# A change to a kernel

A Trainium2 kernel in Tile. Each change is traced through the code before it is run; then its result is given, and at the end why.

## The inputs

From the reference program:

~~~python
D_MODEL = 1024
BATCH = 1
SEQ = 1024
DEPTH = 1
HEAD_DIM = 64
SB_HEADS = 8
SB_WIDTH = SB_HEADS * HEAD_DIM
CONV_GROUPS = 4
CONV_WIDTH_CH = CONV_GROUPS * HEAD_DIM
MEM_HEADS = 4
MEM_WIDTH = MEM_HEADS * HEAD_DIM
MIX_WIDTH = SB_WIDTH + CONV_WIDTH_CH + MEM_WIDTH
N_MEM = 256
CONV_K = 3
SB_BLOCK = 128
EPS = 1e-6
SPLIT_POINTS = [
    SB_WIDTH,
    2 * SB_WIDTH,
    3 * SB_WIDTH,
    3 * SB_WIDTH + CONV_WIDTH_CH,
    3 * SB_WIDTH + 2 * CONV_WIDTH_CH,
    3 * SB_WIDTH + 3 * CONV_WIDTH_CH,
    3 * SB_WIDTH + 3 * CONV_WIDTH_CH + MEM_WIDTH,
]
PROJ_WIDTH = 3 * SB_WIDTH + 3 * CONV_WIDTH_CH + MEM_WIDTH + MIX_WIDTH
kernel_name = "hymba_sbattn_shortconv_memxattn"
_first_inputs = setup_inputs
_narrow_inputs = setup_inputs
~~~

The reference program's inputs, by name, type and shape:

~~~text
x: float32 [1, 1024, 1024]
mem: float32 [1, 256, 1024]
g_in: float32 [1, 1024]
w_in: float32 [1, 1024, 3584]
conv_w: float32 [1, 3, 256]
conv_b: float32 [1, 256]
g_mem: float32 [1, 1024]
w_mem_kv: float32 [1, 1024, 512]
g_sb_out: float32 [1, 512]
g_conv_out: float32 [1, 256]
g_mem_out: float32 [1, 256]
w_out: float32 [1, 1024, 1024]
g_final: float32 [1024]
~~~

## The kernel

This version passes the check below.

~~~python
from contextlib import ExitStack
from itertools import chain
import concourse.bass as bass
import concourse.tile as tile
from concourse import mybir
from concourse._compat import with_exitstack
F32 = mybir.dt.float32
F32R = mybir.dt.float32r
BF16 = mybir.dt.bfloat16
AF = mybir.ActivationFunctionType
ALU = mybir.AluOpType
AX = mybir.AxisListType
P = 128
T = 1024
D = 1024
KC = D // P
TB = T // P
NMEM = 256
EPS = 1e-6
QSCALE = 0.125
RATIO = (1.87, 1.87, 1.87, 1.87, 1.66, 1.66, 1.4, 1.4, 1.4, 1.4, 2.5, 2.5)
H = 512
@with_exitstack
def hymba_kernel(ctx, tc, xT, xr, wp, wv, memT, memr, wmem, cols, eye, wout, gfin, out):
    nc = tc.nc
    PSUM = bass.MemoryType.PSUM
    const = ctx.enter_context(tc.tile_pool(name="const", bufs=1))
    xpool = ctx.enter_context(tc.tile_pool(name="xpool", bufs=16))
    wring = ctx.enter_context(tc.tile_pool(name="wring", bufs=2))
    stg = ctx.enter_context(tc.tile_pool(name="stg", bufs=3))
    vyp = ctx.enter_context(tc.tile_pool(name="vyp", bufs=1))
    ps_pj = ctx.enter_context(tc.tile_pool(name="ps_pj", bufs=2, space=PSUM))
    ps_z = ctx.enter_context(tc.tile_pool(name="ps_z", bufs=1, space=PSUM))
    ps_tr = ctx.enter_context(tc.tile_pool(name="ps_tr", bufs=1, space=PSUM))
    ps_av = ctx.enter_context(tc.tile_pool(name="ps_av", bufs=1, space=PSUM))
    uid = [0]
    def nm(s):
        uid[0] += 1
        return f"{s}_{uid[0]}"
    def pj_tile():
        return ps_pj.tile([P, 2 * H], F32, tag="pj", name=nm("pj"))
    def z_tile():
        return ps_z.tile([P, 2 * H], F32, tag="z", name=nm("z"))
    def tr_tile():
        return ps_tr.tile([P, H], F32, tag="tr", name=nm("tr"))
    def av_tile():
        return ps_av.tile([P, H], F32, tag="av", name=nm("av"))
    def stage(shape=None, dt=F32):
        return stg.tile(shape or [P, T], dt, tag="stg", name=nm("stg"))
    def slot(n, shape, dt, name):
        return vyp.tile(shape, dt, tag=f"s{n}", name=nm(name))
    def f(ap):
        return ap.bitcast(F32)
    col = const.tile([P, 32], F32, name="col")
    gin = lambda k: col[:, k : k + 1]
    gmem = lambda k: col[:, 8 + k : 9 + k]
    gout = lambda c: col[:, 16 + c : 17 + c]
    cw = lambda cc, i: col[:, 24 + 3 * cc + i : 25 + 3 * cc + i]
    cb = lambda cc: col[:, 30 + cc : 31 + cc]
    M = const.tile([P, T], BF16, name="mask")
    ident = const.tile([P, P], F32, name="ident")
    nhalf = const.tile([P, 8], F32, name="nhalf")
    nc.vector.memset(nhalf, -0.5)
    ones = const.tile([P, 2], F32R, name="ones")
    onesf = const.tile([P, 2], F32, name="onesf")
    nc.vector.memset(onesf, 1.0)
    nc.vector.tensor_copy(ones, onesf)
    rstd = const.tile([P, TB], F32, name="rstd")
    rq = const.tile([P, TB], F32, name="rq")
    nrq = const.tile([P, TB], F32, name="nrq")
    rb = const.tile([P, T], F32, name="rb")
    rstdm = const.tile([P, 2], F32, name="rstdm")
    rg = const.tile([P, 3, TB], F32, name="rg")
    sums = const.tile([P, TB], F32, name="sums")
    sumsm = const.tile([P, 2], F32, name="sumsm")
    gsum = [const.tile([P, TB], F32, name=f"gsum{g}") for g in range(3)]
    def inv_rms(dst, src, width, n):
        nc.vector.tensor_scalar(dst, src, 1.0 / n, EPS, op0=ALU.mult, op1=ALU.add)
        nc.gpsimd.tensor_tensor(dst, dst, nhalf[:, 0:width], op=ALU.pow)
    def load_w(src, shape):
        hi = wring.tile(shape, F32R, tag="whi", name=nm("whi"))
        lo = wring.tile(shape, F32R, tag="wlo", name=nm("wlo"))
        raw = wring.tile(shape, F32, tag="wraw", name=nm("wraw"), bufs=1)
        nc.sync.dma_start(out=raw, in_=src)
        nc.scalar.copy(hi, raw)
        nc.gpsimd.tensor_tensor(lo, raw, f(hi), op=ALU.subtract)
        return hi, lo
    def row_stats(j):
        xs = xsp.tile([P, T], F32, tag="xs", name=nm("xs"))
        nc.sync.dma_start(out=xs, in_=xr[j])
        nc.scalar.activation(xs, xs, AF.Square, accum_out=sums[:, j : j + 1])
    xh, xl = [], []
    vps = []
    for _ in range(2):
        t = pj_tile()
        vps += [t[:, 0:H], t[:, H : 2 * H]]
    t = z_tile()
    vps += [t[:, 0:H], t[:, H : 2 * H]]
    vps += [tr_tile(), av_tile()]
    nc.sync.dma_start(out=col, in_=cols)
    start = ExitStack()
    xsp = start.enter_context(tc.tile_pool(name="xsp", bufs=6))
    wsp = start.enter_context(tc.tile_pool(name="wsp", bufs=3))
    xrows = []
    for k in range(KC):
        h = xpool.tile([P, T], F32R, tag="X", name=nm("xh"))
        l = xpool.tile([P, T], F32R, tag="X", name=nm("xl"))
        xs = xsp.tile([P, T], F32, tag="xs", name=nm("xs"))
        nc.sync.dma_start(out=xs, in_=xT[k])
        ws, wh, wl = (wsp.tile([P, H], d, tag=t, name=nm(t))
                      for t, d in (("ws", F32), ("wsh", F32R), ("wsl", F32R)))
        nc.sync.dma_start(out=ws, in_=wv[k])
        nc.scalar.copy(wh, ws)
        nc.gpsimd.tensor_tensor(wl, ws, f(wh), op=ALU.subtract)
        nc.scalar.activation(h, xs, AF.Copy, scale=gin(k))
        nc.vector.scalar_tensor_tensor(l, xs, gin(k), f(h), op0=ALU.mult, op1=ALU.subtract)
        xh.append(h)
        xl.append(l)
        passes = [(a, j) for a in range(3) for j in range(TB)]
        if k == KC - 1:
            passes = [(a, j) for j in range(TB) for a in range(3)]
        for a, j in passes:
            xx, ww = ((h, wh), (h, wl), (l, wh))[a]
            nc.tensor.matmul(vps[j], lhsT=xx[:, j * P : (j + 1) * P], rhs=ww,
                             start=(k == 0 and a == 0), stop=(k == KC - 1 and a == 2))
        if k:
            row_stats(k - 1)
    nc.sync.dma_start(out=ident, in_=eye)
    row_stats(KC - 1)
    inv_rms(rstd, sums, TB, D)
    nc.vector.tensor_scalar(rq, rstd, QSCALE, None, op0=ALU.mult)
    nc.vector.tensor_scalar(nrq, rstd, -QSCALE, None, op0=ALU.mult)
    vh = [[None, None] for _ in range(4)]
    for p in range(4):
        for hf in range(2):
            vh[p][hf] = slot(2 * p + hf, [P, 4, 2, P], F32R, "vh")
    for j in range(TB):
        v3 = vps[j].rearrange("p (h d) -> p h d", d=64)
        for p in range(4):
            dst = vh[p][j // 4][:, j % 4]
            src = v3[:, 2 * p : 2 * p + 2, :]
            nc.scalar.activation(dst[:, :, 0:64], src, AF.Copy, scale=rstd[:, j : j + 1])
            nc.vector.scalar_tensor_tensor(dst[:, :, 64:128], src, rstd[:, j : j + 1],
                                           f(dst[:, :, 0:64]), op0=ALU.mult, op1=ALU.subtract)
    rps = z_tile()
    for j in range(TB):
        nc.tensor.matmul(rps[:, j * P : (j + 1) * P],
                         lhsT=rstd[:, j : j + 1].broadcast_to([P, P]), rhs=ident,
                         start=True, stop=True)
    nc.scalar.copy(rb, rps)
    queue = []
    ready = []
    def prefetch():
        if queue:
            src, shape = queue.pop(0)
            ready.append(load_w(src, shape))
    def next_w():
        if not ready:
            prefetch()
        w = ready.pop(0)
        prefetch()
        return w
    def proj():
        wh, wl = next_w()
        ps = pj_tile()
        for k in range(KC):
            for a, (ww, xx) in enumerate(((wh, xh), (wh, xl), (wl, xh))):
                for hf in range(2):
                    nc.tensor.matmul(ps[:, hf * H : (hf + 1) * H], lhsT=ww[:, k, :],
                                     rhs=xx[k][:, hf * H : (hf + 1) * H],
                                     start=(k == 0 and a == 0), stop=(k == KC - 1 and a == 2))
            yield 1.3
        return ps
    start.close()
    nc.vector.memset(M, 0.0)
    nc.vector.tensor_copy(M[:, 1 : P + 1], ident)
    attn = ExitStack()
    qkp = attn.enter_context(tc.tile_pool(name="qkp", bufs=2))
    stack = attn.enter_context(tc.tile_pool(name="stack", bufs=2))
    sgp = attn.enter_context(tc.tile_pool(name="sgp", bufs=2))
    fp = attn.enter_context(tc.tile_pool(name="fp", bufs=2))
    wtp = attn.enter_context(tc.tile_pool(name="wtp", bufs=2))
    small = attn.enter_context(tc.tile_pool(name="small", bufs=4))
    def head_stacks(dst, src, a):
        top, bot = slice(0, 64), slice(64, 128)
        hs, ls = (top, bot) if a == 0 else (bot, top)
        nc.scalar.copy(dst[hs], src[hs])
        nc.vector.tensor_tensor(dst[ls], src[hs], f(dst[hs]), op=ALU.subtract)
    def q_stacks(qf, a):
        q = stack.tile([P, T], F32R, tag="q", name=nm("q"))
        qs = stack.tile([P, T], F32R, tag="qs", name=nm("qs"))
        head_stacks(q, qf, a)
        nc.sync.dma_start(out=f(qs[0:64]), in_=f(q[64:128]))
        nc.sync.dma_start(out=f(qs[64:128]), in_=f(q[0:64]))
        return q, qs
    def evac_rb(ps, dst=None):
        s = stage() if dst is None else dst
        nc.vector.tensor_tensor(s, ps, rb, op=ALU.mult)
        return s
    def transposed(blocks):
        n0 = P if blocks[0] is None else 0
        tr = tr_tile()
        for i, blk in enumerate(blocks):
            if blk is not None:
                nc.tensor.transpose(tr[:, i * P : (i + 1) * P], blk, ident)
        wh = wtp.tile([P, H], F32R, tag="wth", name=nm("wth"))
        wl = wtp.tile([P, H], F32R, tag="wtl", name=nm("wtl"))
        if n0:
            nc.gpsimd.memset(f(wh[:, 0:P]), 0.0)
            nc.gpsimd.memset(f(wl[:, 0:P]), 0.0)
        nc.scalar.copy(wh[:, n0:], tr[:, n0:])
        nc.vector.tensor_tensor(wl[:, n0:], tr[:, n0:], f(wh[:, n0:]), op=ALU.subtract)
        return wh, wl
    def values(av, w2, lhs, first, last):
        for j2 in range(2):
            for a, w in enumerate(w2):
                nc.tensor.matmul(av[:, 0:256], lhsT=lhs[j2], rhs=w[:, 256 * j2 : 256 * j2 + 256],
                                 start=(first and j2 == 0 and a == 0), stop=(last and j2 == 1 and a == 1))
    def put_y(y, av, a, t0):
        own, oth = (slice(0, 64), slice(64, 128)) if a == 0 else (slice(64, 128), slice(0, 64))
        tmp = small.tile([P, 256], F32, tag="avt", name=nm("avt"), bufs=2)
        nc.scalar.copy(tmp[own], av[oth, 0:256])
        for b in range(2):
            c = slice(P - b * P, 2 * P - b * P)
            nc.vector.tensor_tensor(y[own, t0 + b * P : t0 + (b + 1) * P], av[own, c], tmp[own, c],
                                    op=ALU.add)
    def interleave(first, second):
        ta, tb = sum(c for c, _ in first), sum(c for c, _ in second)
        ia = ib = 0
        ca = cb_ = 0.0
        while ia < len(first) or ib < len(second):
            if ib >= len(second) or (ia < len(first) and ca * tb <= cb_ * ta):
                ca += first[ia][0]
                yield first[ia]
                ia += 1
            else:
                cb_ += second[ib][0]
                yield second[ib]
                ib += 1
    def sb_scores(st, sp, b):
        n, j0, i = T - 256 * sp, 256 * sp, 2 * sp + b
        lo = P * b
        z = z_tile()
        m0 = lo if n > 256 else 0
        for s, qq in enumerate((st["q"], st["qs"])):
            for c0, c1 in ((m0, min(n, H)), (H, n)):
                if c1 > c0:
                    nc.tensor.matmul(z[:, c0:c1], lhsT=qq[:, i * P : (i + 1) * P],
                                     rhs=st["k"][:, j0 + c0 : j0 + c1], start=(s == 0), stop=(s == 1))
        F = fp.tile([P, T], F32, tag="F", name=nm("F"))
        sg = sgp.tile([P, T - 256 * (sp % 2)], F32, tag=f"sg{sp % 2}", name=nm("sg"))
        nc.gpsimd.memset(F[:, lo : lo + 1], 0.0)
        nc.scalar.activation(F[:, lo + 1 : n], z[:, lo : n - 1], AF.Sigmoid, scale=nrq[:, i : i + 1])
        nc.scalar.activation(sg[:, lo:n], z[:, lo:n], AF.Sigmoid, scale=rq[:, i : i + 1])
        nc.vector.tensor_tensor_scan(F[:, lo:n], F[:, lo:n], M[:, 0 : n - lo], 0.0, ALU.mult, ALU.max)
        nc.vector.tensor_tensor(sg[:, lo:n], sg[:, lo:n], F[:, lo:n], op=ALU.mult)
        st["sg", sp, b] = sg
    def sb_apply_steps(st, sp, p, a):
        nblk = TB - 2 * sp
        ng = nblk // 2
        def tr_step(g):
            sg0, sg1 = st["sg", sp, 0], st["sg", sp, 1]
            blk = lambda s, jb: s[:, jb * P : (jb + 1) * P]
            j = 2 * g
            st["w", g] = transposed([blk(sg1, j) if g else None, blk(sg0, j), blk(sg1, j + 1), blk(sg0, j + 1)])
        def av_step(g):
            if g == 0:
                st["av"] = av_tile()
            lhs = [vh[p][(2 * sp + 2 * g + j) // 4][:, (2 * sp + 2 * g + j) % 4, a, :] for j in range(2)]
            values(st["av"], st.pop(("w", g)), lhs, g == 0, g == ng - 1)
            if g == ng - 1:
                put_y(ys[p], st["av"], a, 256 * sp)
        steps = [(0.4, lambda: tr_step(0))]
        for g in range(ng):
            if g + 1 < ng:
                steps.append((0.4, lambda g=g: tr_step(g + 1)))
            steps.append((0.45, lambda g=g: av_step(g)))
        return steps
    def stats_prep(y, st):
        s, hi, lo = stage(), stage(dt=F32R), stage(dt=F32R)
        nc.scalar.activation(s, y, AF.Square)
        nc.scalar.copy(hi, s)
        nc.vector.tensor_tensor(lo, s, f(hi), op=ALU.subtract)
        st["sq"] = (hi, lo)
    def stats_sum(st, g, first):
        tr = tr_tile()
        for j in range(TB):
            for b, w in enumerate(st["sq"]):
                nc.tensor.matmul(tr[:, 2 * j : 2 * j + 2], lhsT=w[:, j * P : (j + 1) * P], rhs=ones,
                                 start=(b == 0), stop=(b == 1))
        t2 = tr[:, 0 : 2 * TB].rearrange("p (j two) -> p j two", two=2)[:, :, 0]
        if first:
            nc.vector.tensor_copy(gsum[g], t2)
        else:
            nc.vector.tensor_tensor(gsum[g], gsum[g], t2, op=ALU.add)
    def group_stats(c):
        st = {}
        g = (0, 0, 0, 0, 1, 1, 2, 2)[c]
        def total():
            stats_sum(st, g, c in (0, 4, 6))
            done.add(f"y{c}")
        defer(3.0, lambda: stats_prep(ys[c], st))
        defer(9.0, total)
    clock = [0.0]
    deferred = []
    def defer(dt, fn):
        deferred.append((clock[0] + dt, fn))
    def advance(dt):
        clock[0] += dt
        for item in [d for d in deferred if d[0] <= clock[0]]:
            deferred.remove(item)
            item[1]()
    ys = [None] * 8
    YSLOT = [8, 0, 1, 2, 9, 3, 4, 5]
    def new_y(c):
        ys[c] = slot(YSLOT[c], [P, T], F32, "y")
    def sb_unit(p, a, qk):
        st = {}
        def setup():
            if a == 0:
                new_y(p)
            st["q"], st["qs"] = q_stacks(qk[0], a)
            st["k"] = stack.tile([P, T], F32R, tag="k", name=nm("k"))
            head_stacks(st["k"], qk[1], a)
        stages = [([((T - 256 * sp) / 512 * 0.44, lambda sp=sp, b=b: sb_scores(st, sp, b)) for b in range(2)],
                   sb_apply_steps(st, sp, p, a)) for sp in range(4)]
        return setup, stages, (p if a else None)
    def mem_unit(h, qk, mkv):
        st = {}
        def setup():
            if h % 2 == 0:
                new_y(6 + h // 2)
            st["q"], st["qs"] = q_stacks(qk[h // 2], h % 2)
        def scores(tq):
            z = z_tile()
            for t4 in range(4):
                t = 4 * tq + t4
                for s, qq in enumerate((st["q"], st["qs"])):
                    nc.tensor.matmul(z[:, t4 * NMEM : (t4 + 1) * NMEM], lhsT=qq[:, t * P : (t + 1) * P],
                                     rhs=mkv[0][:, h, :], start=(s == 0), stop=(s == 1))
            z3 = z.rearrange("p (t m) -> p t m", m=NMEM)
            mx = small.tile([P, 4], F32, tag="mx", name=nm("mx"))
            sm = small.tile([P, 4], F32, tag="sm", name=nm("sm"))
            nc.vector.tensor_reduce(mx, z3, axis=AX.X, op=ALU.max)
            nc.vector.tensor_tensor(mx, mx, nrq[:, 4 * tq : 4 * tq + 4], op=ALU.mult)
            e = sgp.tile([P, 4, NMEM], F32, tag="sg0", name=nm("e"))
            for t4 in range(4):
                nc.scalar.activation(e[:, t4], z3[:, t4], AF.Exp, bias=mx[:, t4 : t4 + 1],
                                     scale=rq[:, 4 * tq + t4 : 4 * tq + t4 + 1], accum_out=sm[:, t4 : t4 + 1])
            nc.vector.reciprocal(sm, sm)
            nc.vector.tensor_tensor(e, e, sm.unsqueeze(2).broadcast_to([P, 4, NMEM]), op=ALU.mult)
            st["e", tq] = e
        def tr_step(tq, tp):
            e = st["e", tq]
            blk = lambda mb, b: e[:, 2 * tp + b, mb * P : (mb + 1) * P]
            st["w", tp] = transposed([blk(0, 1), blk(0, 0), blk(1, 1), blk(1, 0)])
        def av_step(tq, tp):
            av = av_tile()
            values(av, st.pop(("w", tp)), [mkv[1][:, mb, h, :] for mb in range(2)], True, True)
            put_y(ys[6 + h // 2], av, h % 2, 512 * tq + 256 * tp)
        stages = [([(0.9, lambda tq=tq: scores(tq))],
                   [(0.4, lambda tq=tq: tr_step(tq, 0)), (0.4, lambda tq=tq: tr_step(tq, 1)),
                    (0.45, lambda tq=tq: av_step(tq, 0)), (0.45, lambda tq=tq: av_step(tq, 1))])
                  for tq in range(2)]
        return setup, stages, (6 + h // 2 if h % 2 else None)
    def qk_proj(kinds, res):
        for kind in kinds:
            ps = yield from proj()
            dst = qkp.tile([P, T], F32, tag="qk", name=nm("qk"))
            if kind == "q":
                nc.scalar.copy(dst, ps)
            else:
                evac_rb(ps, dst)
            res.append(dst)
    def gate(c):
        ps = yield from proj()
        yield from after(f"y{c}")
        y = ys[c]
        gz = evac_rb(ps)
        sg = stage()
        nc.scalar.activation(sg, gz, AF.Sigmoid)
        nc.vector.scalar_tensor_tensor(y, y, gout(c), gz, op0=ALU.mult, op1=ALU.mult)
        nc.gpsimd.tensor_tensor(y, y, sg, op=ALU.mult)
    def after(name):
        while name not in done:
            yield None
    def mark(name):
        done.add(name)
        yield 0.0
    def conv(cc, need=None):
        ps = yield from proj()
        c1 = evac_rb(ps)
        ps = yield from proj()
        if need:
            yield from after(need)
        new_y(4 + cc)
        y = ys[4 + cc]
        cu = stage()
        nc.vector.tensor_tensor(c1, c1, rb, op=ALU.mult)
        nc.vector.tensor_tensor(cu, ps, c1, op=ALU.mult)
        nc.scalar.activation(y, cu, AF.Identity, scale=cw(cc, 2), bias=cb(cc))
        nc.vector.scalar_tensor_tensor(y[:, 0 : T - 1], cu[:, 1:T], cw(cc, 1), y[:, 0 : T - 1],
                                       op0=ALU.mult, op1=ALU.add)
        nc.vector.scalar_tensor_tensor(y[:, 0 : T - 2], cu[:, 2:T], cw(cc, 0), y[:, 0 : T - 2],
                                       op0=ALU.mult, op1=ALU.add)
        ps = yield from proj()
        bb = evac_rb(ps)
        nc.vector.tensor_tensor(y, y, bb, op=ALU.mult)
        group_stats(4 + cc)
    mem_ps = []
    def mem_chunk(k2):
        if k2 == 0:
            for j in range(2):
                xs = stage()
                nc.sync.dma_start(out=xs, in_=memr[j])
                nc.scalar.activation(xs, xs, AF.Square, accum_out=sumsm[:, j : j + 1])
            inv_rms(rstdm, sumsm, 2, D)
            mem_ps.append(pj_tile())
        ps = mem_ps[0]
        ms = stage([P, 2, NMEM])
        nc.sync.dma_start(out=ms, in_=memT[k2])
        mhl = stage([P, 4, NMEM], F32R)
        mh, ml = mhl[:, 0:2], mhl[:, 2:4]
        for kk in range(2):
            k = 2 * k2 + kk
            nc.scalar.activation(mh[:, kk], ms[:, kk], AF.Copy, scale=gmem(k))
            nc.vector.scalar_tensor_tensor(ml[:, kk], ms[:, kk], gmem(k), f(mh[:, kk]),
                                           op0=ALU.mult, op1=ALU.subtract)
        wh, wl = next_w()
        for kk in range(2):
            k = 2 * k2 + kk
            for a, (ww, mm) in enumerate(((wh, mh), (wl, mh), (wh, ml))):
                for m in range(2):
                    nc.tensor.matmul(ps[:, m * H : (m + 1) * H], lhsT=mm[:, kk, m * P : (m + 1) * P],
                                     rhs=ww[:, kk, :], start=(k == 0 and a == 0),
                                     stop=(k == KC - 1 and a == 2))
            yield 1.3
    def mem_kv(res):
        yield from after("a1")
        ps = mem_ps[0]
        mk = slot(2, [P, 4, NMEM], F32R, "mk")
        mv = slot(3, [P, 2, 4, P], F32R, "mv")
        mkf = []
        for m in range(2):
            mkf.append(small.tile([P, NMEM], F32, tag="avt", name=nm("mkf"), bufs=2))
            nc.scalar.activation(mkf[m], ps[:, m * H : m * H + NMEM], AF.Copy, scale=rstdm[:, m : m + 1])
            src = ps[:, m * H + NMEM : (m + 1) * H].rearrange("p (h d) -> p h d", d=64)
            nc.scalar.activation(mv[:, m, :, 0:64], src, AF.Copy, scale=rstdm[:, m : m + 1])
            nc.vector.scalar_tensor_tensor(mv[:, m, :, 64:128], src, rstdm[:, m : m + 1],
                                           f(mv[:, m, :, 0:64]), op0=ALU.mult, op1=ALU.subtract)
        tr = tr_tile()
        for c in range(2):
            for m in range(2):
                nc.tensor.transpose(tr[:, c * NMEM + m * P : c * NMEM + (m + 1) * P],
                                    mkf[m][:, c * P : (c + 1) * P], ident)
            for a in range(2):
                head_stacks(mk[:, 2 * c + a], tr[:, c * NMEM : (c + 1) * NMEM], a)
        res += [mk, mv]
    done = set()
    def attention(units):
        flat = []
        for n, (need, (setup, stages, last)) in enumerate(units):
            for i, (sc, ap) in enumerate(stages):
                flat.append((n, i, sc, ap))
        steps = [(0.0, units[0][0], units[0][1][0])] + [(c, None, fn) for c, fn in flat[0][2]]
        for m, (n, i, sc, ap) in enumerate(flat):
            need, (setup, stages, last) = units[n]
            if n + 1 < len(units) and i == len(stages) // 2:
                steps.append((0.0, units[n + 1][0], units[n + 1][1][0]))
            nxt = flat[m + 1][2] if m + 1 < len(flat) else []
            steps += [(c, None, fn) for c, fn in interleave(nxt, ap)]
            steps[-1] += (RATIO[n],)
            if last is not None and i == len(stages) - 1:
                steps.append((0.0, None, lambda c=last: (done.add(f"a{c}"), group_stats(c))))
        return steps
    def run(steps, bg, ratio):
        debt = 0.0
        for cost, need, fn, *r in steps:
            while debt > 0 or (need and need not in done):
                c = next(bg, None)
                if c is None:
                    assert not (need and need not in done), need
                    debt = 0.0
                    break
                advance(c)
                debt -= c
            fn()
            advance(cost)
            debt += cost * ratio
            ratio = r[0] if r else ratio
        for c in bg:
            advance(c if c is not None else 1e9)
    U = lambda n: (wp[n], [P, KC, P])
    queue += [U(0), U(4)]
    W = [(wmem[n], [P, 2, H]) for n in range(4)]
    queue += [U(n) for n in (1, 5, 12, 8, 10, 2, 6)]
    queue += [W[0], U(16), W[1], U(20), W[2], U(14), W[3], U(15)]
    queue += [U(n) for n in (17, 3, 7, 18, 13, 9, 11, 21, 22, 23, 19)]
    qk0, qk1, qk2, qk3, qm, mkv = [], [], [], [], [], []
    for _ in qk_proj("qk", qk0):
        pass
    bg = chain(
        qk_proj("qk", qk1), mark("qk1"), conv(0), qk_proj("qk", qk2), mark("qk2"),
        mem_chunk(0), gate(0), mem_chunk(1), gate(4), mem_chunk(2), qk_proj("q", qm), mem_chunk(3),
        mem_kv(mkv), qk_proj("q", qm), mark("qm"), gate(1),
        qk_proj("qk", qk3), mark("qk3"), gate(2),
        conv(1, "a7"), gate(5), gate(6), gate(7), gate(3))
    done.add("qk0")
    units = [(f"qk{p}", sb_unit(p, a, (qk0, qk1, qk2)[p])) for p in range(3) for a in range(2)]
    units += [("qm", mem_unit(h, qm, mkv)) for h in range(4)]
    units += [("qk3", sb_unit(3, a, qk3)) for a in range(2)]
    run(attention(units), bg, RATIO[0])
    inv_rms(rg[:, 0], gsum[0], TB, 512)
    inv_rms(rg[:, 1], gsum[1], TB, 256)
    inv_rms(rg[:, 2], gsum[2], TB, 256)
    attn.close()
    post = ctx.enter_context(tc.tile_pool(name="post", bufs=2))
    gf = post.tile([P, D], F32, name="gf", bufs=1)
    nc.sync.dma_start(out=gf, in_=gfin.partition_broadcast(P))
    order = [4, 5, 6, 7, 0, 1, 2, 3]
    woh, wol = [None] * 8, [None] * 8
    for n, c in enumerate(order):
        hi = xpool.tile([P, D], F32R, tag="X", name=nm("woh"))
        lo = xpool.tile([P, D], F32R, tag="X", name=nm("wol"))
        raw = post.tile([P, D], F32, tag="wor", name=nm("wor"), bufs=3)
        nc.sync.dma_start(out=raw, in_=wout[c])
        nc.scalar.copy(hi, raw)
        eng = nc.gpsimd if n % 2 else nc.vector
        eng.tensor_tensor(lo, raw, f(hi), op=ALU.subtract)
        woh[c], wol[c] = hi, lo
    ssf = post.tile([P, TB], F32, name="ssf", bufs=1)
    for j in range(TB):
        acc = post.tile([P, D], F32, tag="acc", name=nm("acc"), bufs=3)
        nc.sync.dma_start(out=acc, in_=xr[j])
        yh = post.tile([P, 8, P], F32R, tag="yh", name=nm("yh"))
        yl = post.tile([P, 8, P], F32R, tag="yl", name=nm("yl"))
        for c in order:
            src = ys[c][:, j * P : (j + 1) * P]
            nc.scalar.copy(yh[:, c], src)
            nc.vector.tensor_tensor(yl[:, c], src, f(yh[:, c]), op=ALU.subtract)
        for g, cs in ((1, (4, 5)), (2, (6, 7)), (0, (0, 1, 2, 3))):
            ps = z_tile() if g == 2 else pj_tile()
            for c in cs:
                for a, (yy, ww) in enumerate(((yh, woh), (yh, wol), (yl, woh))):
                    for hf in range(2):
                        nc.tensor.matmul(ps[:, hf * H : (hf + 1) * H], lhsT=yy[:, c, :],
                                         rhs=ww[c][:, hf * H : (hf + 1) * H],
                                         start=(c == cs[0] and a == 0), stop=(c == cs[-1] and a == 2))
            nc.vector.scalar_tensor_tensor(acc, ps, rg[:, g, j : j + 1], acc, op0=ALU.mult, op1=ALU.add)
        junk = post.tile([P, D], F32, tag="junk", name=nm("junk"))
        nc.scalar.activation(junk, acc, AF.Square, accum_out=ssf[:, j : j + 1])
        inv_rms(ssf[:, j : j + 1], ssf[:, j : j + 1], 1, D)
        nc.vector.scalar_tensor_tensor(acc, acc, ssf[:, j : j + 1], gf, op0=ALU.mult, op1=ALU.mult)
        nc.sync.dma_start(out=out[j], in_=acc)
def kernel(**inputs):
    import numpy as np
    import concourse.bacc as bacc
    from concourse.bass_utils import run_bass_kernel_spmd
    a = {k: np.asarray(v) for k, v in inputs.items()}
    x = a["x"][0][::-1]
    mem = a["mem"][0]
    w_in = a["w_in"][0]
    starts = list(range(0, 1024, 128)) + list(range(1536, 3584, 128))
    w_tiles = [w_in[:, s : s + 128].reshape(KC, P, P).transpose(1, 0, 2) for s in starts]
    def column(v):
        return np.asarray(v).reshape(-1, P).T
    conv_w = a["conv_w"][0]
    cols = np.concatenate(
        [column(a["g_in"][0]), column(a["g_mem"][0]), column(a["g_sb_out"][0]),
         column(a["g_conv_out"][0]), column(a["g_mem_out"][0])]
        + [conv_w[:, c * P : (c + 1) * P].T for c in range(2)]
        + [column(a["conv_b"][0])], axis=1)
    arrays = {
        "xT": x.T.reshape(KC, P, T),
        "xr": x.reshape(TB, P, D),
        "wp": np.stack(w_tiles),
        "wv": w_in[:, 1024:1536].reshape(KC, P, H),
        "memT": mem.T.reshape(KC // 2, 2, P, NMEM).transpose(0, 2, 1, 3),
        "memr": mem.reshape(2, P, D),
        "wmem": a["w_mem_kv"][0].reshape(KC // 2, 2, P, H).transpose(0, 2, 1, 3),
        "cols": cols,
        "eye": np.eye(P, dtype=np.float32),
        "wout": a["w_out"][0].reshape(KC, P, D),
        "gfin": a["g_final"],
    }
    arrays = {f"in_{k}": np.ascontiguousarray(v) for k, v in arrays.items()}
    nc = bacc.Bacc("TRN2", target_bir_lowering=False, num_devices=1)
    args = [nc.dram_tensor(k, v.shape, mybir.dt.from_np(v.dtype), kind="ExternalInput").ap()
            for k, v in arrays.items()]
    args.append(nc.dram_tensor("out", (TB, P, D), F32, kind="ExternalOutput").ap())
    with tile.TileContext(nc) as tc:
        hymba_kernel(tc, *args)
    r = run_bass_kernel_spmd(nc, [arrays], core_ids=[0])
    got = r.results[0]["out"].reshape(T, D)
    return np.ascontiguousarray(got[::-1])[None]
~~~

## The check

Each version is built for the chip and then run in the instruction-level simulator with its race detector on. The run must end, and the outputs must be finite and agree with the reference within bounds. A version can fail by a data race, a semaphore race, a deadlock, NaN or inf, wrong values, a read of memory that it has not written, or a refusal by the build. The simulator fills memory that was never written with NaN and refuses most reads of bytes that still belong to an earlier tile. Tile gives a tile its slot at its first write; tiles of one tag take their slots in the order in which the code first writes them, while other ready work may be reordered; a deadlock over slots is found when the kernel is built.

## Change 1, to the kernel above

~~~diff
--- before.py
+++ after.py
@@ -18,6 +18,8 @@
 NMEM = 256
 EPS = 1e-6
 QSCALE = 0.125
+PJ_BUFS = 3
+TR_BUFS = 2
 RATIO = (1.87, 1.87, 1.87, 1.87, 1.66, 1.66, 1.4, 1.4, 1.4, 1.4, 2.5, 2.5)
 H = 512
 @with_exitstack
@@ -29,16 +31,16 @@
     wring = ctx.enter_context(tc.tile_pool(name="wring", bufs=2))
     stg = ctx.enter_context(tc.tile_pool(name="stg", bufs=3))
     vyp = ctx.enter_context(tc.tile_pool(name="vyp", bufs=1))
-    ps_pj = ctx.enter_context(tc.tile_pool(name="ps_pj", bufs=2, space=PSUM))
+    ps_pj = ctx.enter_context(tc.tile_pool(name="ps_pj", bufs=PJ_BUFS, space=PSUM))
     ps_z = ctx.enter_context(tc.tile_pool(name="ps_z", bufs=1, space=PSUM))
-    ps_tr = ctx.enter_context(tc.tile_pool(name="ps_tr", bufs=1, space=PSUM))
+    ps_tr = ctx.enter_context(tc.tile_pool(name="ps_tr", bufs=TR_BUFS, space=PSUM))
     ps_av = ctx.enter_context(tc.tile_pool(name="ps_av", bufs=1, space=PSUM))
     uid = [0]
     def nm(s):
         uid[0] += 1
         return f"{s}_{uid[0]}"
     def pj_tile():
-        return ps_pj.tile([P, 2 * H], F32, tag="pj", name=nm("pj"))
+        return ps_pj.tile([P, H], F32, tag="pj", name=nm("pj"))
     def z_tile():
         return ps_z.tile([P, 2 * H], F32, tag="z", name=nm("z"))
     def tr_tile():
@@ -90,13 +92,10 @@
         nc.sync.dma_start(out=xs, in_=xr[j])
         nc.scalar.activation(xs, xs, AF.Square, accum_out=sums[:, j : j + 1])
     xh, xl = [], []
-    vps = []
-    for _ in range(2):
-        t = pj_tile()
-        vps += [t[:, 0:H], t[:, H : 2 * H]]
+    vps = [pj_tile() for _ in range(PJ_BUFS)]
     t = z_tile()
     vps += [t[:, 0:H], t[:, H : 2 * H]]
-    vps += [tr_tile(), av_tile()]
+    vps += [tr_tile() for _ in range(TR_BUFS)] + [av_tile()]
     nc.sync.dma_start(out=col, in_=cols)
     start = ExitStack()
     xsp = start.enter_context(tc.tile_pool(name="xsp", bufs=6))
@@ -105,15 +104,21 @@
     for k in range(KC):
         h = xpool.tile([P, T], F32R, tag="X", name=nm("xh"))
         l = xpool.tile([P, T], F32R, tag="X", name=nm("xl"))
-        xs = xsp.tile([P, T], F32, tag="xs", name=nm("xs"))
-        nc.sync.dma_start(out=xs, in_=xT[k])
         ws, wh, wl = (wsp.tile([P, H], d, tag=t, name=nm(t))
                       for t, d in (("ws", F32), ("wsh", F32R), ("wsl", F32R)))
+        xs = xsp.tile([P, T], F32, tag="xs", name=nm("xs"))
+        parts = [slice(c, c + T // 4) for c in range(0, T, T // 4)] if k == 0 else [slice(0, T)]
+        nc.sync.dma_start(out=xs[:, parts[0]], in_=xT[k][:, parts[0]])
         nc.sync.dma_start(out=ws, in_=wv[k])
-        nc.scalar.copy(wh, ws)
-        nc.gpsimd.tensor_tensor(wl, ws, f(wh), op=ALU.subtract)
-        nc.scalar.activation(h, xs, AF.Copy, scale=gin(k))
-        nc.vector.scalar_tensor_tensor(l, xs, gin(k), f(h), op0=ALU.mult, op1=ALU.subtract)
+        for c in parts[1:]:
+            nc.sync.dma_start(out=xs[:, c], in_=xT[k][:, c])
+        for n, c in enumerate(parts):
+            nc.scalar.activation(h[:, c], xs[:, c], AF.Copy, scale=gin(k))
+            if n == 0:
+                nc.scalar.copy(wh, ws)
+                nc.gpsimd.tensor_tensor(wl, ws, f(wh), op=ALU.subtract)
+            nc.vector.scalar_tensor_tensor(l[:, c], xs[:, c], gin(k), f(h[:, c]),
+                                           op0=ALU.mult, op1=ALU.subtract)
         xh.append(h)
         xl.append(l)
         passes = [(a, j) for a in range(3) for j in range(TB)]
@@ -160,17 +165,18 @@
         w = ready.pop(0)
         prefetch()
         return w
-    def proj():
+    HALVES = (slice(0, H), slice(H, 2 * H))
+    def proj(evac):
         wh, wl = next_w()
-        ps = pj_tile()
-        for k in range(KC):
-            for a, (ww, xx) in enumerate(((wh, xh), (wh, xl), (wl, xh))):
-                for hf in range(2):
-                    nc.tensor.matmul(ps[:, hf * H : (hf + 1) * H], lhsT=ww[:, k, :],
-                                     rhs=xx[k][:, hf * H : (hf + 1) * H],
+        for hf in HALVES:
+            ps = pj_tile()
+            for k in range(KC):
+                for a, (ww, xx) in enumerate(((wh, xh), (wh, xl), (wl, xh))):
+                    nc.tensor.matmul(ps, lhsT=ww[:, k, :], rhs=xx[k][:, hf],
                                      start=(k == 0 and a == 0), stop=(k == KC - 1 and a == 2))
-            yield 1.3
-        return ps
+                if k % 2:
+                    yield 1.3
+            evac(ps, hf)
     start.close()
     nc.vector.memset(M, 0.0)
     nc.vector.tensor_copy(M[:, 1 : P + 1], ident)
@@ -193,10 +199,8 @@
         nc.sync.dma_start(out=f(qs[0:64]), in_=f(q[64:128]))
         nc.sync.dma_start(out=f(qs[64:128]), in_=f(q[0:64]))
         return q, qs
-    def evac_rb(ps, dst=None):
-        s = stage() if dst is None else dst
-        nc.vector.tensor_tensor(s, ps, rb, op=ALU.mult)
-        return s
+    def evac_rb(dst):
+        return lambda ps, hf: nc.vector.tensor_tensor(dst[:, hf], ps, rb[:, hf], op=ALU.mult)
     def transposed(blocks):
         n0 = P if blocks[0] is None else 0
         tr = tr_tile()
@@ -299,8 +303,8 @@
         def total():
             stats_sum(st, g, c in (0, 4, 6))
             done.add(f"y{c}")
-        defer(3.0, lambda: stats_prep(ys[c], st))
-        defer(9.0, total)
+        defer(6.0, lambda: stats_prep(ys[c], st))
+        defer(12.0, total)
     clock = [0.0]
     deferred = []
     def defer(dt, fn):
@@ -365,22 +369,21 @@
         return setup, stages, (6 + h // 2 if h % 2 else None)
     def qk_proj(kinds, res):
         for kind in kinds:
-            ps = yield from proj()
             dst = qkp.tile([P, T], F32, tag="qk", name=nm("qk"))
             if kind == "q":
-                nc.scalar.copy(dst, ps)
+                yield from proj(lambda ps, hf: nc.scalar.copy(dst[:, hf], ps))
             else:
-                evac_rb(ps, dst)
+                yield from proj(evac_rb(dst))
             res.append(dst)
     def gate(c):
-        ps = yield from proj()
+        gz = stage()
+        yield from proj(evac_rb(gz))
+        sg = stage()
+        nc.scalar.activation(sg, gz, AF.Sigmoid)
+        nc.gpsimd.tensor_tensor(gz, gz, sg, op=ALU.mult)
         yield from after(f"y{c}")
         y = ys[c]
-        gz = evac_rb(ps)
-        sg = stage()
-        nc.scalar.activation(sg, gz, AF.Sigmoid)
         nc.vector.scalar_tensor_tensor(y, y, gout(c), gz, op0=ALU.mult, op1=ALU.mult)
-        nc.gpsimd.tensor_tensor(y, y, sg, op=ALU.mult)
     def after(name):
         while name not in done:
             yield None
@@ -388,24 +391,24 @@
         done.add(name)
         yield 0.0
     def conv(cc, need=None):
-        ps = yield from proj()
-        c1 = evac_rb(ps)
-        ps = yield from proj()
+        c1, cu = stage(), stage()
+        def evac_u(ps, hf):
+            nc.vector.tensor_tensor(cu[:, hf], ps, c1[:, hf], op=ALU.mult)
+        yield from proj(evac_rb(c1))
+        nc.gpsimd.tensor_tensor(c1, c1, rb, op=ALU.mult)
+        yield from proj(evac_u)
         if need:
             yield from after(need)
         new_y(4 + cc)
         y = ys[4 + cc]
-        cu = stage()
-        nc.vector.tensor_tensor(c1, c1, rb, op=ALU.mult)
-        nc.vector.tensor_tensor(cu, ps, c1, op=ALU.mult)
         nc.scalar.activation(y, cu, AF.Identity, scale=cw(cc, 2), bias=cb(cc))
         nc.vector.scalar_tensor_tensor(y[:, 0 : T - 1], cu[:, 1:T], cw(cc, 1), y[:, 0 : T - 1],
                                        op0=ALU.mult, op1=ALU.add)
         nc.vector.scalar_tensor_tensor(y[:, 0 : T - 2], cu[:, 2:T], cw(cc, 0), y[:, 0 : T - 2],
                                        op0=ALU.mult, op1=ALU.add)
-        ps = yield from proj()
-        bb = evac_rb(ps)
-        nc.vector.tensor_tensor(y, y, bb, op=ALU.mult)
+        bb = stage()
+        yield from proj(evac_rb(bb))
+        nc.gpsimd.tensor_tensor(y, y, bb, op=ALU.mult)
         group_stats(4 + cc)
     mem_ps = []
     def mem_chunk(k2):
@@ -415,8 +418,7 @@
                 nc.sync.dma_start(out=xs, in_=memr[j])
                 nc.scalar.activation(xs, xs, AF.Square, accum_out=sumsm[:, j : j + 1])
             inv_rms(rstdm, sumsm, 2, D)
-            mem_ps.append(pj_tile())
-        ps = mem_ps[0]
+            mem_ps.extend([pj_tile(), pj_tile()])
         ms = stage([P, 2, NMEM])
         nc.sync.dma_start(out=ms, in_=memT[k2])
         mhl = stage([P, 4, NMEM], F32R)
@@ -431,20 +433,19 @@
             k = 2 * k2 + kk
             for a, (ww, mm) in enumerate(((wh, mh), (wl, mh), (wh, ml))):
                 for m in range(2):
-                    nc.tensor.matmul(ps[:, m * H : (m + 1) * H], lhsT=mm[:, kk, m * P : (m + 1) * P],
+                    nc.tensor.matmul(mem_ps[m], lhsT=mm[:, kk, m * P : (m + 1) * P],
                                      rhs=ww[:, kk, :], start=(k == 0 and a == 0),
                                      stop=(k == KC - 1 and a == 2))
             yield 1.3
     def mem_kv(res):
         yield from after("a1")
-        ps = mem_ps[0]
         mk = slot(2, [P, 4, NMEM], F32R, "mk")
         mv = slot(3, [P, 2, 4, P], F32R, "mv")
         mkf = []
         for m in range(2):
             mkf.append(small.tile([P, NMEM], F32, tag="avt", name=nm("mkf"), bufs=2))
-            nc.scalar.activation(mkf[m], ps[:, m * H : m * H + NMEM], AF.Copy, scale=rstdm[:, m : m + 1])
-            src = ps[:, m * H + NMEM : (m + 1) * H].rearrange("p (h d) -> p h d", d=64)
+            nc.scalar.activation(mkf[m], mem_ps[m][:, 0:NMEM], AF.Copy, scale=rstdm[:, m : m + 1])
+            src = mem_ps[m][:, NMEM:H].rearrange("p (h d) -> p h d", d=64)
             nc.scalar.activation(mv[:, m, :, 0:64], src, AF.Copy, scale=rstdm[:, m : m + 1])
             nc.vector.scalar_tensor_tensor(mv[:, m, :, 64:128], src, rstdm[:, m : m + 1],
                                            f(mv[:, m, :, 0:64]), op0=ALU.mult, op1=ALU.subtract)
@@ -528,7 +529,8 @@
         eng = nc.gpsimd if n % 2 else nc.vector
         eng.tensor_tensor(lo, raw, f(hi), op=ALU.subtract)
         woh[c], wol[c] = hi, lo
-    ssf = post.tile([P, TB], F32, name="ssf", bufs=1)
+    nc.vector.tensor_scalar(gf, gf, float(D) ** 0.5, None, op0=ALU.mult)
+    ssf = post.tile([P, TB, 3], F32, name="ssf", bufs=1)
     for j in range(TB):
         acc = post.tile([P, D], F32, tag="acc", name=nm("acc"), bufs=3)
         nc.sync.dma_start(out=acc, in_=xr[j])
@@ -538,20 +540,31 @@
             src = ys[c][:, j * P : (j + 1) * P]
             nc.scalar.copy(yh[:, c], src)
             nc.vector.tensor_tensor(yl[:, c], src, f(yh[:, c]), op=ALU.subtract)
-        for g, cs in ((1, (4, 5)), (2, (6, 7)), (0, (0, 1, 2, 3))):
-            ps = z_tile() if g == 2 else pj_tile()
+        zt = z_tile()
+        groups = [(1, (4, 5), [pj_tile(), pj_tile()]), (2, (6, 7), [zt[:, hf] for hf in HALVES]),
+                  (0, (0, 1, 2, 3), [tr_tile(), tr_tile()])]
+        todo = [(g, hf) for g in range(3) for hf in range(2)]
+        if j == TB - 1:
+            todo = [(0, 0), (0, 1), (1, 0), (1, 1), (2, 0), (2, 1)]
+        for n, hf in todo:
+            g, cs, ps = groups[n]
             for c in cs:
                 for a, (yy, ww) in enumerate(((yh, woh), (yh, wol), (yl, woh))):
-                    for hf in range(2):
-                        nc.tensor.matmul(ps[:, hf * H : (hf + 1) * H], lhsT=yy[:, c, :],
-                                         rhs=ww[c][:, hf * H : (hf + 1) * H],
-                                         start=(c == cs[0] and a == 0), stop=(c == cs[-1] and a == 2))
-            nc.vector.scalar_tensor_tensor(acc, ps, rg[:, g, j : j + 1], acc, op0=ALU.mult, op1=ALU.add)
+                    nc.tensor.matmul(ps[hf], lhsT=yy[:, c, :], rhs=ww[c][:, HALVES[hf]],
+                                     start=(c == cs[0] and a == 0), stop=(c == cs[-1] and a == 2))
+            nc.vector.scalar_tensor_tensor(acc[:, HALVES[hf]], ps[hf], rg[:, g, j : j + 1],
+                                           acc[:, HALVES[hf]], op0=ALU.mult, op1=ALU.add)
         junk = post.tile([P, D], F32, tag="junk", name=nm("junk"))
-        nc.scalar.activation(junk, acc, AF.Square, accum_out=ssf[:, j : j + 1])
-        inv_rms(ssf[:, j : j + 1], ssf[:, j : j + 1], 1, D)
-        nc.vector.scalar_tensor_tensor(acc, acc, ssf[:, j : j + 1], gf, op0=ALU.mult, op1=ALU.mult)
-        nc.sync.dma_start(out=out[j], in_=acc)
+        sj = ssf[:, j]
+        for n, hf in enumerate(HALVES):
+            nc.scalar.activation(junk[:, hf], acc[:, hf], AF.Square, accum_out=sj[:, n : n + 1])
+        nc.vector.scalar_tensor_tensor(sj[:, 2:3], sj[:, 0:1], D * EPS, sj[:, 1:2],
+                                       op0=ALU.add, op1=ALU.add)
+        nc.gpsimd.tensor_tensor(sj[:, 2:3], sj[:, 2:3], nhalf[:, 0:1], op=ALU.pow)
+        for hf in HALVES:
+            nc.vector.scalar_tensor_tensor(acc[:, hf], acc[:, hf], sj[:, 2:3], gf[:, hf],
+                                           op0=ALU.mult, op1=ALU.mult)
+            nc.sync.dma_start(out=out[j][:, hf], in_=acc[:, hf])
 def kernel(**inputs):
     import numpy as np
     import concourse.bacc as bacc
~~~

### Trace

1. The diff, in its order.
 - `PJ_BUFS = 3`, `TR_BUFS = 2`. The `pj` tile shrinks from [P,1024] to [P,512] F32; `vps` is rebuilt.
 - Input loop: `xs` for k=0 is loaded and split in four column quarters; wh/wl move after the first.
 - `proj(evac)`: two halves, one bank each, with a yield on odd k and an evacuation per half.
 - `evac_rb` returns a closure over rb[:, hf].
 - `group_stats`: delays 3/9 become 6/12.
 - `qk_proj`, `gate`, `conv`: destinations in `qk` or `stg` are filled by halves; some multiplies move to gpsimd.
 - `mem_chunk`, `mem_kv`: two pj tiles.
 - Tail: `gf` is scaled by sqrt(D), `ssf` becomes [P,TB,3], groups use pj/z/tr banks, and the output is stored by halves.

2. PSUM. pj takes 3 × 2 KiB = 3 banks, z 2, tr 2, av 1: 8 banks, all that the Trainium skill's PSUM page gives. `vps` has 3+2+2+1 = 8 entries for TB = 8, each a bank of its own. Each half holds one accumulation group per bank, and `start` is set only at k=0, a=0. While `mem_ps` holds two pj slots, `proj` still has the third, one half at a time. This closes.

3. Input loop. The k=0 parts are 0:256, 256:512, 512:768 and 768:1024, covering T. h[:, c] is written before l[:, c] reads it, and wh before wl. The matmuls follow all four parts. This closes.

4. Arithmetic. The gate was (y·gout·gz)·sg and is now y·gout·(gz·sg). The tail has (s0 + D·EPS + s1)^-0.5 times sqrt(D), which equals (s/D + EPS)^-0.5. Columns 0 and 1 of `sj` are written by `accum_out` before the add reads them. The new gpsimd operands (gz, sg, c1, rb, y, bb, sj) are all in SBUF, which suits the rule that GpSimd cannot touch PSUM. Closed.

5. `stg` has 3 slots. `stats_prep` writes s, hi, lo, and `nc.vector.tensor_tensor(lo, s, f(hi), ...)` needs all three at once. Which tiles may be live then without blocking? A tile whose remaining uses need no further `stg` tile (gz after sg is done, bb, mhl) can be released by ready work. Two intervals differ:
 - gate: from the first gz write to the first sg write, since gz is released only after `tensor_tensor(gz, gz, sg)`.
 - conv: from the first c1 write to the first cu write, since c1 is last read by `evac_u`, which writes cu.
 Question: does any `stats_prep` fall inside one?

6. Background yields of 1.3, numbered. `proj` yields at k=1,3,5,7 of each half, 8 in all. qk1 1-16, conv(0) 17-40, qk2 41-56, mem_chunk(0) 57-58, gate(0) 59-66, mem_chunk(1) 67-68, gate(4) 69-76, mem_chunk(2) 77-78, q 79-86, mem_chunk(3) 87-88, q 89-96, gate(1) 97-104, qk3 105-120, gate(2) 121-128, conv(1) 129-152. The first evacuation runs on resuming after a proj's 4th yield. The intervals are therefore conv(0) 21-28, gate(0) 63-66, gate(4) 73-76, gate(1) 101-104, gate(2) 125-128, conv(1) 133-140.

7. Step costs. A sb unit is 4.4 scores + 8.5 apply = 12.9; a mem unit is 5.2. The first scores of each next unit sit in the previous unit's last stage. Yields taken = debt/1.3 rounded up.
 - Event 0, end of unit 1: S = 1.76 + 25.8 = 27.56, debt 51.54, yield 40. Its prep, 6 later, falls in qk2. conv(0)'s own event comes on resuming after 40, so it falls there too.
 - Event 1, end of unit 3: S = 53.36, debt 99.78, yield 77. Prep falls in 79-86, outside.
 - Event 2: unit 4's first stage gives 4.72·1.87, then 8.18·1.66, and unit 5 gives 12.04·1.66. Debt 142.17, yield 110. Prep is in qk3, outside.
 - No `after` yields None up to here: y0, y4, a1 and y1 are done when reached. The needs qk1, qk2 and qm are met as well.

8. Event 6, end of unit 7: 142.175 + 2.6·1.66 + 2.6·1.4 + 5.2·1.4 = 157.411, yield 122, debt -1.189. The clock from there: 0.9; yield 123 (2.2); 0.4, 0.4, 0.45 (3.45); yield 124 (4.75); 0.45 (5.2); 0.9 (6.1). The prep fires at 6.1, before yield 125 is fetched and hence before gate(2) first writes gz. It misses by one step; this one closes.

9. Event 7, end of unit 9: added cost is 5.2 + 2.6 + (1.7 + 1.76) = 11.26 at 1.4, giving debt 173.175. 173.175/1.3 = 133.2, so yield 134 is in hand and debt is -1.025. c1's first half was written on resuming after 132. Unit 10's first stage runs .66, .4, .4, .45, .4, .45:
 - .66 and .4: clock 1.06, debt .459; yield 135, clock 2.36.
 - .4 and .45: clock 3.21, debt .349; yield 136, clock 4.51.
 - .4 and .45: clock 5.36, debt .239; yield 137, clock 6.66, which passes 6.0.
 `stats_prep(ys[7])` fires with yield 137 in hand. cu is first written only on resuming after 140. The event is inside 133-140, three yields from the far end.

10. Does the former code contradict this count? There c1 was evacuated after the whole proj, on resuming after 136, and cu after 144. The delay of 3 fired at clock 3.21 with yield 135 in hand, before c1 existed. The count agrees with a passing version. The new c1 write comes four yields earlier and the delay is longer.

11. Slots at that point. The first-write order of tag `stg` is c1, s, hi, lo, cu. c1, s and hi fill the three slots, earlier tiles at best all gone. lo needs one released:
 - s waits for its reader, the lo subtraction.
 - hi waits for the same subtraction, and for matmuls in `stats_sum`.
 - c1 waits for `nc.vector.tensor_tensor(cu[:, hf], ps, c1[:, hf], ...)`, whose output cu may be first written only after lo.
 Could reordering help? c1's second-half evacuation and `c1 *= rb` can go ahead, but neither ends c1's life. cu may not overtake lo within the tag. The cycle is lo → c1 → cu → lo, with no other exit.

12. Remaining places. `mem_kv` reads `mem_ps[m]` with the same column split as before. In the tail, each j writes two pj halves, one z tile and two tr tiles; 3, 1 and 2 slots suffice, as each is read only into `acc`. Nothing fails earlier.

13. Weighing. One fault is found: a slot cycle on `stg` between conv(1)'s c1/cu and the statistics of y7. It follows from fixed Python order, so it holds on every schedule and would be met while the kernel is built, before any value is computed. The forecast is a deadlock over slots.

Verdict before the run: it deadlocks (chance of passing: 6 in 100).

### Result

The version deadlocked.

~~~text
DeadlockException: Deadlock detected!
Tile stg_783_3972 (needed by I-3975, InstTensorTensor from kernel.py::287) is waiting for a slot of tag 'stg' of pool 'stg' (bufs=3); all of that tag's slots are held by stg_730_3750, stg_781_3970, stg_782_3971.
Tile wraw_875_4456 (needed by I-4457, InstDMACopy from kernel.py::86) is waiting for a slot of tag 'wraw' of pool 'wring' (bufs=1); all of that tag's slots are held by wraw_845_4296.
Tile whi_843_4294 (needed by I-4298, InstTensorCopy from kernel.py::87) is waiting for a slot of tag 'whi' of pool 'wring' (bufs=2); all of that tag's slots are held by whi_777_3957, whi_811_4134.
Tile pj_832_4227 (needed by I-4228, InstMatmult from kernel.py::175) is waiting for a slot of tag 'pj' of pool 'ps_pj' (bufs=3); all of that tag's slots are held by pj_780_3963, pj_801_4075, pj_814_4140.
Tile z_895_4575 (needed by I-4576, InstMatmult from kernel.py::252) is waiting for a slot of tag 'z' of pool 'ps_z' (bufs=1); all of that tag's slots are held by z_881_4506.
Tile F_906_4625 (needed by I-4627, InstMemset from kernel.py::256) is waiting for a slot of tag 'F' of pool 'fp' (bufs=2); all of that tag's slots are held by F_882_4509, F_896_4578.
Tile sg_883_4510 (needed by I-4513, InstActivation from kernel.py::258) is waiting for a slot of tag 'sg0' of pool 'sgp' (bufs=2); all of that tag's slots are held by sg_836_4254, sg_849_4313.
If the tiles on a line above must be live at the same time, raise bufs= for their tag or give some of them another tag.
  line 604, in kernel: with tile.TileContext(nc) as tc:
~~~

## Trying a fix

Step 11 found this cycle: `stg_783` is `lo`, waiting at I-3975; `stg_730` is `c1`, `stg_781` is `s`, `stg_782` is `hi`. With `bufs=3`, `stats_prep` must need only two tiles; changing it there also covers every gate's `gz`-to-`sg` interval.

~~~diff
--- before.py
+++ after.py
@@ -282,8 +282,8 @@
         return steps
     def stats_prep(y, st):
-        s, hi, lo = stage(), stage(dt=F32R), stage(dt=F32R)
-        nc.scalar.activation(s, y, AF.Square)
-        nc.scalar.copy(hi, s)
-        nc.vector.tensor_tensor(lo, s, f(hi), op=ALU.subtract)
+        lo, hi = stage(dt=F32R), stage(dt=F32R)
+        nc.scalar.activation(f(lo), y, AF.Square)
+        nc.scalar.copy(hi, f(lo))
+        nc.vector.tensor_tensor(lo, f(lo), f(hi), op=ALU.subtract)
         st["sq"] = (hi, lo)
     def stats_sum(st, g, first):
~~~

Beside `c1`, `lo` and `hi` fill three slots; `stats_sum` frees two without needing `cu`. The hidden twin closes too: `stats_prep(ys[3])` comes due at clock 6.5, yield 181, after `gate(3)` writes `gz` but before `sg`. The subtraction in place keeps the values, and no space is added. The risk is the F32 view of an F32R tile, which `qs` and `wh` already use, and later stages not yet run. Chance of passing: 88 in 100.

The patched version was refused by the build.

~~~text
DOES NOT COMPILE: [INTERNAL_ERROR] [NCC_INLA001] Unhandled exception with message: === BIR verification failed ===
Reason: Instruction output is consumed by FP32r matmult I-1640 but is not rounded to FP32r
Instruction: I-1581
Opcode: Activation
Instruction Source: (Activation: I-1581)Source Kernel "kernel:"File "kernel.py",line 285
Output index: 0
Argument AP:
Access Pattern: [[1024,128],[1,1024]]
Offset: 0
Memory Location: {stg_278_1579}@SB<0,109792>(128x4096)#Internal DebugInfo: <stg_278_1579||[128, 1024]>
[cut]
~~~

### A second try, on top of the first

The first try's cause was not refuted: the deadlock message is gone and the build now stops at BIR verification, but its patch fell short. I-1581 is the Activation at line 285, `nc.scalar.activation(f(lo), y, AF.Square)`. It writes unrounded F32 into `stg_278`, and the message names the FP32r matmult I-1640, one that `stats_sum` issues on `lo`, as a consumer of that output. So the square needs storage that no F32R matmul reads, while `stats_prep` still takes only two `stg` tiles. Rounding the square into `lo` would lose the part that `lo` exists to keep. Tag `F` of pool `fp` already has plain F32 tiles of [P, T], open until `attn.close()`. Putting `s` there leaves `hi` and `lo` in `stg`, both written as F32R.

~~~diff
--- before.py
+++ after.py
@@ -282,8 +282,9 @@
         return steps
     def stats_prep(y, st):
-        lo, hi = stage(dt=F32R), stage(dt=F32R)
-        nc.scalar.activation(f(lo), y, AF.Square)
-        nc.scalar.copy(hi, f(lo))
-        nc.vector.tensor_tensor(lo, f(lo), f(hi), op=ALU.subtract)
+        s = fp.tile([P, T], F32, tag="F", name=nm("F"))
+        hi, lo = stage(dt=F32R), stage(dt=F32R)
+        nc.scalar.activation(s, y, AF.Square)
+        nc.scalar.copy(hi, s)
+        nc.vector.tensor_tensor(lo, s, f(hi), op=ALU.subtract)
         st["sq"] = (hi, lo)
     def stats_sum(st, g, first):
~~~

`c1` or `gz` plus `hi` and `lo` make three `stg` tiles, and `s` leaves `F` once `lo` is formed. No F32R matmul reads `s`; no space is added. The new risk is `F` order: later scores wait for `s`, which needs its finished `y`. That `y` rests on earlier steps, and the second `F` slot can rotate while `lo` waits for `stats_sum`. Values are those of the former arithmetic. Chance of passing: 87 in 100.

The patched version passed the check.

The build and simulation accept two `stg` tiles in `stats_prep` with `s` in `F`; no run tested the `gate(3)` case alone, and the patched version was not run on a chip. The patch cures the fault for the check; `s` now takes one of the two `F` slots while it lives. In the first cause, "must need only two tiles" is too strong: `evac_u` writing into `c1` would also break this cycle.

## Why change 1 failed

The deciding rule is the check's own: tiles of one tag are first written in code order, so a tile whose release needs a later first write of that tag holds its slot against every tile between. In the former kernel the statistics of y7 were prepared before `c1` was written, which kept these lines safe. A second rule stopped the first try and not change 1: the build refused an Activation whose output, not rounded to FP32r, lies in a tile that an FP32r matmult reads, although the subtraction in place overwrites it first. The kernel's `memset` through `f(wh[:, 0:P])` and its DMAs into `f(qs[0:64])` are accepted, so the rule does not bar every write through an F32 view.

On a chip. The build stops while the instructions are being ordered, so no program exists and nothing reaches a chip.

On a chip. The build stops while the instructions are being ordered, so no program exists and nothing reaches a chip.

The trace in hindsight. The forecast was right, by the true cause; steps 9 and 11 decided it. The message agrees: between `pj_780_3963` and `stg_781_3970` lie ids for six matmuls, k = 0 and 1 of the second projection's first half, ending at yield 137. Recounted debts of 157.411 and 173.175 and the clock of 6.66 hold. Step 13's single fault is short by one on a recount: step 9's count was not carried on to `stats_prep(ys[3])`, which falls between `gz` and `sg` of `gate(3)`. Step 6's list of intervals is short for the same reason: it leaves out gate(5) 157-160, gate(6) 165-168, gate(7) 173-176 and gate(3) 181-184, of which only the last takes a `stats_prep`. The near miss in step 8 drew no complaint. The patched version passes with the change's tail unaltered, so the tail is sound for the check.

To carry over. When a change moves a tile's first write earlier or delays deferred work, replay the interleaving to its end and count the tag's live tiles at each deferred allocation. Include any tile whose release needs a later first write in the same tag.
